# A change to a kernel

A Trainium2 kernel in raw Bass. Each change is traced through the code before it is run; then its result is given, and at the end why.

## The inputs

From the reference program:

~~~python
D_MODEL = 1024
BATCH = 1
SEQ = 512
DEPTH = 1
DEC_BATCH = 8
DEC_SEQ = 16
PAST_LEN = 1024
CHUNK = 64
Q_BLOCK = 128
MLA_HEADS = 8
NOPE_DIM = 64
ROPE_DIM = 32
V_DIM = 64
Q_LORA = 384
KV_LORA = 256
ROPE_THETA = 10000.0
ATTN_SCALE = (NOPE_DIM + ROPE_DIM) ** -0.5
ML_HEADS = 4
ML_DIM = 128
ML_WIDTH = ML_HEADS * ML_DIM
CONV_W = 4
MIX_WIDTH = MLA_HEADS * V_DIM + ML_WIDTH
IN_SIZES = (Q_LORA, KV_LORA, ROPE_DIM, ML_WIDTH, ML_WIDTH, ML_WIDTH, ML_WIDTH, 2 * ML_HEADS)
IN_SPLITS = tuple(int(v) for v in np.cumsum(IN_SIZES)[:-1])
IN_COLS = int(sum(IN_SIZES))
N_EXPERTS = 32
TOP_K = 4
D_FF = 1024
SWIGLU_LIMIT = 7.0
SWIGLU_ALPHA = 1.702
MOE_BLOCK = 128
ALPHA_RES = (2.0 * DEPTH) ** 0.25
BETA_INIT = (8.0 * DEPTH) ** -0.25
EPS = 1e-5
kernel_name = 'mla_mlstm_moe_streaming_step'
~~~

The reference program's inputs, by name, type and shape:

~~~text
x_prompt: float32 [1, 512, 1024]
x_sample: float32 [8, 16, 1024]
c_prompt: float32 [1, 1024]
c_sample: float32 [8, 1024]
cache_ckv: float32 [1, 8, 1024, 256]
cache_kr: float32 [1, 8, 1024, 32]
state_C: float32 [1, 8, 4, 128, 128]
state_n: float32 [1, 8, 4, 128]
state_m: float32 [1, 8, 4]
state_conv: float32 [1, 8, 3, 1024]
w_ada: float32 [1, 1024, 6144]
b_ada: float32 [1, 6144]
w_in: float32 [1, 1024, 2728]
b_if: float32 [1, 8]
conv_w: float32 [1, 4, 1024]
conv_b: float32 [1, 1024]
q_norm_g: float32 [1, 384]
w_uq: float32 [1, 384, 768]
kv_norm_g: float32 [1, 256]
w_uk: float32 [1, 256, 8, 64]
w_uv: float32 [1, 256, 8, 64]
ml_norm_g: float32 [1, 512]
w_o: float32 [1, 1024, 1024]
ln1_g: float32 [1, 1024]
ln1_b: float32 [1, 1024]
router_w: float32 [1, 1024, 32]
router_b: float32 [1, 32]
w_up: float32 [1, 32, 1024, 2048]
b_up: float32 [1, 32, 2048]
w_down: float32 [1, 32, 1024, 1024]
b_down: float32 [1, 32, 1024]
ln2_g: float32 [1, 1024]
ln2_b: float32 [1, 1024]
~~~

## The kernel

This version passes the check below. Parts that the changes do not touch are left out, as marked.

~~~python
import numpy as np
import concourse.bass as bass
from concourse import mybir
F32 = mybir.dt.float32
I32 = mybir.dt.int32
U32 = mybir.dt.uint32
ALU = mybir.AluOpType
ACT = mybir.ActivationFunctionType
AX = mybir.AxisListType
P = 128
D = 1024
KD = D // P
SEQ = 512
DEC_B, DEC_T = 8, 16
PAST = 1024
NT = (SEQ + DEC_B * DEC_T) // P
NP_T = SEQ // P
TOK = NT * P
H, NOPE, ROPE, VD = 8, 64, 32, 64
QK = NOPE + ROPE
Q_LORA, KV_LORA = 384, 256
MH, MD = 4, 128
MW = MH * MD
IN_COLS = Q_LORA + KV_LORA + ROPE + 4 * MW + 2 * MH
ZC = Q_LORA + KV_LORA + ROPE
NE, TOPK, FF = 32, 4, 1024
ATTN_SCALE = float((NOPE + ROPE) ** -0.5)
ALPHA = float(2.0 ** 0.25)
EPS = 1e-5
LIMIT, SW_ALPHA = 7.0, 1.702
NEG = -1e30
CB = 3
# ... lines 33 to 39 stand in the diff
C_IOTA = C_BIND + DEC_B
C_ROPE = C_IOTA + P
C_TOK = C_ROPE + NT * ROPE
NCONST = C_TOK + NT
R_SEL4, R_RESET, R_SELC = 0, MH * P, MH * P + TOK
NROWS = R_SELC + 2 * P
def const_tables():
    c = np.zeros((P, NCONST), np.float32)
    p = np.arange(P)
    c[:, C_ID:C_ID + P] = np.eye(P)
    c[:, C_TRI:C_TRI + P] = p[:, None] < p[None, :]
    c[:, C_ONE:C_ONE + P] = 1.0
    c[:, C_NEGP:C_NEGP + P] = np.where(p[:, None] > p[None, :], NEG, 0)
    same = p[:, None] // DEC_T == p[None, :] // DEC_T
    c[:, C_NEGS:C_NEGS + P] = np.where(same & (p[:, None] <= p[None, :]), 0, NEG)
    c[:, C_NEGA:C_NEGA + P] = np.where((p[:, None] < 64) & (p[None, :] >= 64), NEG, 0)
    c[:, C_BIND:C_BIND + DEC_B] = p[:, None] // DEC_T == np.arange(DEC_B)
    c[:, C_IOTA:C_IOTA + P] = np.arange(P)
    half = ROPE // 2
    inv = np.float32(10000.0) ** (-np.arange(half, dtype=np.float32) / np.float32(half))
    for t in range(NT):
        pos = (t * P + p if t < NP_T else PAST + p % DEC_T).astype(np.float32)
        ang = pos[:, None] * inv
        c[:, C_ROPE + t * ROPE:C_ROPE + t * ROPE + half] = np.cos(ang)
        c[:, C_ROPE + t * ROPE + half:C_ROPE + (t + 1) * ROPE] = np.sin(ang)
        c[:, C_TOK + t] = t * P + p
    r = np.zeros((1 + DEC_B, NROWS), np.float32)
    for h in range(MH):
        r[h, R_SEL4 + h * P:R_SEL4 + (h + 1) * P] = 1.0
    tok = np.arange(TOK)
    r[:, R_RESET:R_RESET + TOK] = np.where(tok < SEQ, tok % P != 0, tok % DEC_T != 0)
    r[0, R_SELC:R_SELC + P] = 1.0
    for b in range(DEC_B):
        r[1 + b, R_SELC + P + b * DEC_T:R_SELC + P + (b + 1) * DEC_T] = 1.0
    return c, r
class Views:
    pass
class Chain:
    def __init__(self, sem):
        self.sem, self.n = sem, 0
    def __call__(self, eng, ins):
        ins.then_inc(self.sem, 1)
        self.n += 1
        eng.wait_ge(self.sem, self.n)
def spread_rows(eng, dst, v, part, n, sem):
    src = v.d_e9[:, part * D:(part + n) * D]
# ... lines 86 to 91 left out
def make_views(nc, ctx):
    v = Views()
    arena = ctx.enter_context(nc.sbuf_tensor("arena", [P, 53100], F32))
    def cut(off, *dims):
        n = int(np.prod(dims))
        assert off + n <= 53100, (off, n)
        ap = arena[:, off:off + n]
        if len(dims) == 1:
            return ap
        names = "abcd"[:len(dims)]
        return ap.rearrange("p (%s) -> p %s" % (" ".join(names), " ".join(names)),
                            **{k: d for k, d in zip(names, dims)})
    v.cut = cut
# ... lines 105 to 114 left out
    v.mix = cut(22764, NT, D)
    v.wuq = cut(48492, 3, H * QK)
    v.wuk = cut(50796, 2, H * NOPE)
    v.wuv = cut(51820, 2, H * VD)
# ... lines 119 to 122 left out
IG, LF, T1, T2, FC, M, A, B = range(8)
# ... lines 124 to 127 left out
def til(ap):
    return ap.rearrange("p (b t) -> p b t", b=NP_T)
def stage_project(nc, I, O, v, s, S):
    x = v.cut(22764, NT, D)
    uT = v.cut(27884, KD, TOK)
    RING = 3
    ring = v.cut(33004, RING, KD, 512)
    xpP = v.cut(45292, 8, SEQ + 3)
    xpS = v.cut(45292 + 8 * (SEQ + 3), 8, DEC_B, DEC_T + 3)
    c9 = v.cut(45292, 2, D)
    m0 = 45292 + 8 * 667
    scT = v.cut(12728, KD, 32)
    ssT = v.cut(m0 + 72, 2, KD, 9)
    cw = v.cut(m0 + 216, KD, 29)
# ... lines 142 to 145 left out
    tail = v.tail = v.cut(m0 + 1456, KD, 27)
    assert m0 + 1456 + 216 <= 52900
    crow = v.cut(27884, D)
    first = [v.cut(4536, KD, D), v.cut(33004 + 4096, KD, D)]
    spare = [v.cut(4536, KD, 512), v.cut(23788, KD, 512)]
    slots = [ring[:, 0], ring[:, 1], ring[:, 2]] + spare
    wg = v.cut(8632, KD, 2 * MH)
# ... lines 153 to 158 left out
    quads = [[first[0][:, :, 0:512], first[0][:, :, 512:], first[1][:, :, 0:512], first[1][:, :, 512:]],
             [first[0][:, :, 0:512], first[0][:, :, 512:], ring[:, 2], spare[1]],
# ... lines 161 to 177 left out
    with nc.Block() as block:
        @block.sync
        def _(sp):
            sp.dma_start(v.const, I["const"]).then_inc(s["const_in"], 16)
            sp.dma_start(v.rows[0:9, :], I["rows"]).then_inc(s["const_in"], 16)
            for h, at in ((0, (3, 1)), (1, (4, 2))):
                for g in range(2):
                    sp.dma_start(first[g][:, 4 * h:4 * h + 4, :], wada[:, 4 * h:4 * h + 4, g * D:(g + 1) * D]
                                 ).then_inc(s["ring_in"][at[g]], 16)
            sp.dma_start(x[:, 0:NP_T, :], I["x_prompt"][0].rearrange("(t p) d -> p t d", p=P)).then_inc(s["x_in"], 16)
            sp.dma_start(x[:, NP_T, :], I["x_sample"].rearrange("b t d -> (b t) d")).then_inc(s["x_in"], 16)
            def load_in(kind):
                dst, slot, _ = where[kind]
                _, a, n = cut_in[[c[0] for c in cut_in].index(kind)]
                sp.dma_start(dst[:, :, 0:n], win[:, :, a:a + n]).then_inc(s["ring_in"][slot], 16)
            def load_ada(n, dst, slot):
                sp.dma_start(dst, wada[:, :, n * 512:(n + 1) * 512]).then_inc(s["ring_in"][slot], 16)
# ... lines 195 to 197 left out
            sp.dma_start(first[0], wada[:, :, 2 * D:3 * D]).then_inc(s["ring_in"][3], 16)
            load_ada(6, ring[:, 2], 2)
            sp.wait_ge(s["xT_acc"], KD + 2)
# ... lines 201 to 280 left out
        def _(pe):
            pe.wait_ge(s["const_in"], 32)
            pe.wait_ge(s["c_silu"], 1)
            for k in range(KD):
# ... lines 285 to 288 left out
            for k in range(KD):
# ... lines 290 to 293 left out
            def quad_half(q, bank, h):
                for k in range(4 * h, 4 * h + 4):
                    for c in range(4):
                        ins = pe.matmul(bank[32 * c:32 * c + 32, :], scT[:, k, :], quads[q][c][:, k, :],
                                        start=(k == 0), stop=(k == KD - 1))
                return ins
            pe.wait_ge(s["ring_in"][3], 16)
            pe.wait_ge(s["ring_in"][1], 16)
            quad_half(0, S[1], 0)
            pe.wait_ge(s["ring_in"][4], 16)
            pe.wait_ge(s["ring_in"][2], 16)
# ... lines 305 to 309 left out
            pe.wait_ge(s["x_in"], 32)
            for k in range(KD):
                if k >= 2:
                    pe.wait_ge(s["uT_out"], k - 1)
                for t in range(NP_T):
                    ins = pe.transpose(S[5 + k % 2][:, t * P:(t + 1) * P], x[:, t, k * P:(k + 1) * P], v.ident)
                ins.then_inc(s["xT_acc"], 1)
            for g in range(2):
                pe.wait_ge(s["cw_ready"], 1) if g == 0 else pe.wait_ge(s["uT_out"], KD - 1)
                for k in range(4):
                    ins = pe.transpose(S[7 - 2 * g][:, k * P:(k + 1) * P],
                                       x[:, NP_T, (4 * g + k) * P:(4 * g + k + 1) * P], v.ident)
                ins.then_inc(s["xT_acc"], 1)
            pe.wait_ge(s["uT_out"], KD + 2)
            for i, (kind, piece, t, (a, b)) in enumerate(accs):
                if i in quad_at:
                    q = quad_at[i]
                    for slot, n in quad_due[q].items():
                        pe.wait_ge(s["ring_in"][slot], n)
# ... lines 329 to 333 left out
                if i == last_acc["g"] + 2:
                    pe.wait_ge(s["gates_ready"], 1)
                    for j in range(2):
                        for tt in range(NT):
                            bank, c = (5 + j, tt * P) if tt < NP_T else (7, j * P)
                            ins = pe.transpose(S[bank][0:4, c:c + P], v.gates[:, tt, 4 * j:4 * j + 4], v.ident)
                    ins.then_inc(s["gate_acc"], 1)
                pe.wait_ge(s["ring_in"][slot], due)
# ... lines 342 to 344 left out
                for k in range(KD):
                    if kind in "qk":
                        ins = pe.matmul(ps[:, 0:b - a], w[:, k, t * P:(t + 1) * P], uT[:, k, a:b],
                                        start=(k == 0), stop=(k == KD - 1))
                    else:
                        ins = pe.matmul(ps[:, 0:b], uT[:, k, t * P:(t + 1) * P], w[:, k, 0:b],
                                        start=(k == 0), stop=(k == KD - 1))
                ins.then_inc(s["proj_acc"], 1)
        @block.vector
        def _(dve):
# ... lines 355 to 360 left out
            dve.tensor_copy(scT[:, :, 0:9], S[0][:, 0:KD * 9].rearrange("p (k n) -> p k n", k=KD)
                            ).then_inc(s["cT_ready"], 1)
            dve.wait_ge(s["head_turned"], 2)
            dve.tensor_copy(cw, S[7][:, 0:KD * 29].rearrange("p (k n) -> p k n", k=KD)).then_inc(s["cw_ready"], 1)
# ... lines 365 to 379 left out
            for k in range(KD):
# ... lines 381 to 383 left out
            for g in range(2):
                dve.wait_ge(s["xT_acc"], KD + 1 + g)
# ... lines 386 to 425 left out
            x1, x2 = v.z[:, :, ZC - 32:ZC - 16], v.z[:, :, ZC - 16:ZC]
            dve.tensor_tensor(rt[:, 0], x1, cos, ALU.mult)
            dve.tensor_tensor(rt[:, 1], x2, sin, ALU.mult)
            dve.tensor_tensor(rt[:, 2], x1, sin, ALU.mult)
            link(dve.tensor_tensor(rt[:, 3], x2, cos, ALU.mult))
            dve.tensor_tensor(x1, rt[:, 0], rt[:, 1], ALU.subtract)
# ... lines 432 to 455 left out
            first, firstI = bat(r(T1, Sm))[:, :, 0:1], bat(r(IG2, Sm))[:, :, 0:1]
            dve.wait_ge(s["m0_in"], 16)
            m0c = seg12(0, slice(4, 12)).unsqueeze(2)
            link(dve.tensor_tensor(first, first, m0c, ALU.add))
            link(dve.tensor_tensor(firstI, firstI, first, ALU.max))
            link(dve.memset(first, NEG))
            link(dve.tensor_tensor_scan(r(M, Sm), r(T1, Sm), r(IG2, Sm), 0.0, ALU.add, ALU.max))
            dve.tensor_tensor(r(A), r(FC), r(M), ALU.subtract)
            dve.tensor_tensor(r(B), r(IG), r(FC), ALU.subtract)
# ... lines 465 to 470 left out
            for i, src, dst in ((0, A, Q2), (1, B, Q3)):
                dve.tensor_tensor(til(r(dst, Pm)), til(r(src, Pm)),
                                  seg12(i, slice(0, 4)).unsqueeze(2).to_broadcast([4, NP_T, P]), ALU.add)
# ... lines 474 to 483 left out
def stage_mlstm(nc, I, O, v, s, S):
# ... lines 485 to 497 left out
    tmp = v.cut(o + 1026, 2, MD + 1)
# ... lines 499 to 512 left out
    crow = v.cut(o + 256, D)
    o += 256 + D
# ... lines 515 to 520 left out
    units = [(t, hh) for t in range(NP_T) for hh in range(MH)] + [(NP_T, hh) for hh in range(MH)]
    NU = len(units)
    with nc.Block() as block:
        @block.sync
        def _(sp):
# ... lines 526 to 535 left out
            sp.dma_start(O["new_ckv_p"][0, 0].rearrange("(t p) n -> p t n", p=P),
                         v.z[:, 0:NP_T, Q_LORA:Q_LORA + KV_LORA]).then_inc(s["out1"], 16)
            sp.dma_start(O["new_ckv_s"][0].rearrange("b t n -> (b t) n"),
                         v.z[:, NP_T, Q_LORA:Q_LORA + KV_LORA]).then_inc(s["out1"], 16)
            sp.dma_start(O["new_kr_p"][0, 0].rearrange("(t p) n -> p t n", p=P),
                         v.z[:, 0:NP_T, ZC - ROPE:ZC]).then_inc(s["out1"], 16)
            sp.dma_start(O["new_kr_s"][0].rearrange("b t n -> (b t) n"), v.z[:, NP_T, ZC - ROPE:ZC]
# ... lines 543 to 550 left out
            sp.wait_ge(s["C_new"], MH * NP_T)
            sp.dma_start(O["new_C_p"][0, 0].rearrange("h d e -> d h e"), C[:, 0:4, 0:MD]).then_inc(s["C_out"], 16)
            sp.wait_ge(s["C_new"], MH * NP_T + MH)
# ... lines 554 to 561 left out
        def _(pool):
            pool.memset(qm, 0.0)
            s["pool"](pool, pool.memset(vm, 0.0))
            for hh in range(MH):
                if hh >= 2:
                    pool.wait_ge(s["num_acc"], MH * NP_T + hh - 1)
                pool.tensor_copy(qm[:, hh % 2, :, 0:DEC_T],
                                 v.qk[:, hh, SEQ:].rearrange("p (b t) -> p b t", b=DEC_B))
                pool.tensor_tensor(vm[:, hh % 2], v.va[:, NP_T, hh, :].unsqueeze(1).to_broadcast([P, DEC_B, MD + 1]),
# ... lines 571 to 573 left out
        def _(act):
# ... lines 575 to 583 left out
            for u, (t, hh) in enumerate(units):
# ... lines 585 to 592 left out
                act.activation(tmp[:, u % 2, :], S[2 + u % 2][:, 129:258], ACT.Copy,
                               scale=colv[:, t, 1, hh:hh + 1]).then_inc(s["tmp_ready"], 1)
        @block.tensor
        def _(pe):
            for k in range(KD):
# ... lines 598 to 605 left out
            for t in range(NT):
                for q, src in enumerate((B, Q2, Q3, NM)):
# ... lines 608 to 610 left out
            def pre(u):
# ... lines 612 to 619 left out
                neg = C_NEGP if t < NP_T else C_NEGS
# ... lines 621 to 623 left out
            def products(u):
# ... lines 625 to 633 left out
                if t < NP_T:
# ... lines 635 to 660 left out
        def _(dve):
# ... lines 662 to 680 left out
            def close(u):
# ... lines 682 to 685 left out
                link(dve.tensor_tensor(nd[:, u % 2, :], b[:, 0:129], tmp[:, u % 2, :], ALU.add))
                if t < NP_T:
# ... lines 688 to 716 left out
def stage_prompt_attention(nc, I, O, v, s, S):
    v.qT = qT = v.cut(15064, H, TOK)
    wuq, wuk, wuv = v.wuq, v.wuk, v.wuv
    kT = v.cut(27884, H, SEQ)
    vP = v.cut(31980, NP_T, H * VD)
    cqT = v.cut(34028, 3, TOK)
    v.ckT = ckT = v.cut(35948, 2, TOK)
    v.ukT = ukT = v.cut(37228, H, KV_LORA)
    qt = v.cut(39276, 2, H, QK)
    Pr = v.cut(40812, 2, SEQ)
    PT = v.cut(41836, 2, NP_T, P)
    v.cache = [v.cut(42860, KD, KV_LORA), v.cut(44908, KD, KV_LORA), v.cut(12504, KD, KV_LORA)]
    v.krc = [v.cut(46956, KD, QK), v.cut(21208, KD, QK), v.cut(20184, KD, QK)]
    rot = v.cut(21976, 4, H, ROPE // 2)
    mx = v.cut(22488, 4, 2)
    v.newk = v.cut(48492, DEC_B, KV_LORA)
    yz = v.cut(20952, D // 4)
# ... lines 734 to 736 left out
    units = [(t, h) for t in range(NP_T) for h in range(H)]
# ... lines 738 to 740 left out
    fill = [("k", h) for h in range(H)] + [("v", t) for t in range(NP_T)]
# ... lines 742 to 744 left out
    with nc.Block() as block:
        @block.sync
        def _(sp):
            sp.wait_ge(s["zeros_ready"], 1)
            sp.dma_start(v.d_y[NE * U:, :].rearrange("(p b) (q d) -> p (b q) d", p=P, q=4),
                         yz.unsqueeze(1).to_broadcast([P, 4 * (MAX_UNITS - NE) * U // P, D // 4])
# ... lines 751 to 759 left out
        def _(pool):
# ... lines 761 to 763 left out
            for t in range(NT):
                pool.wait_ge(s["prep_out"], where[("q", t, 1)] + 1)
                x1, x2 = qt[:, t % 2, :, NOPE:NOPE + 16], qt[:, t % 2, :, NOPE + 16:]
                cos = tab[:, t, 0:16].unsqueeze(1).to_broadcast([P, H, 16])
                sin = tab[:, t, 16:32].unsqueeze(1).to_broadcast([P, H, 16])
                pool.tensor_tensor(rot[:, 0], x1, cos, ALU.mult)
                pool.tensor_tensor(rot[:, 1], x2, sin, ALU.mult)
                pool.tensor_tensor(rot[:, 2], x1, sin, ALU.mult)
                s["pool"](pool, pool.tensor_tensor(rot[:, 3], x2, cos, ALU.mult))
                pool.tensor_tensor(x1, rot[:, 0], rot[:, 1], ALU.subtract)
# ... lines 774 to 856 left out
        def _(act):
            for i, it in enumerate(prep):
# ... lines 859 to 868 left out
                elif it[0] == "ck":
                    act.activation(ckT[:, :, it[1] * P:(it[1] + 1) * P],
                                   ps[:, 0:256].rearrange("p (k n) -> p k n", k=2), ACT.Copy)
                    n = H if it[1] < NP_T else 1
                    dst = kT[NOPE:QK, 0:n, it[1] * P:(it[1] + 1) * P] if it[1] < NP_T else v.krnew[NOPE:QK, :, :]
# ... lines 874 to 912 left out
                t, hh = units[u]
                dve.wait_ge(s["at_exp"], u + 1)
                link(dve.reciprocal(mx[:, 3, u % 2:u % 2 + 1], mx[:, 2, u % 2:u % 2 + 1]))
                dve.wait_ge(s["at_O"], u + 1)
                dve.tensor_scalar(v.mix[:, t, hh * VD:(hh + 1) * VD], S[4 + u % 2][:, 0:VD],
                                  mx[:, 3, u % 2:u % 2 + 1], None, ALU.mult).then_inc(s["at_out"], 1)
            for i in range(NT * MH):
                ins = dve.bn_aggr(mv[:, i, :], st[:, i, :])
            link(ins)
            dve.tensor_scalar(rs[:, 0, :], mv[:, :, 1], EPS, None, ALU.add).then_inc(s["var_ready"], 1)
            dve.wait_ge(s["rs_root"], 1)
            link(dve.reciprocal(rs[:, 0, :], rs[:, 1, :]))
            for t in range(NT):
                for hh in range(MH):
                    i = 4 * t + hh
                    dve.tensor_scalar(hml[:, i, :], hml[:, i, :], mv[:, i, 0:1], rs[:, 0, i:i + 1],
                                      ALU.subtract, ALU.mult)
                link(dve.tensor_tensor(v.so[:, t, :], v.so[:, t, :], gml, ALU.mult))
                dve.tensor_tensor(v.mix[:, t, MW:], hml[:, 4 * t:4 * t + 4, :].rearrange("p h e -> p (h e)"),
                                  v.so[:, t, :], ALU.mult).then_inc(s["ml_ready"], 1)
            maximum(0)
            for u in range(NU + 1):
                if u + 1 < NU:
                    maximum(u + 1)
                if u < NU:
                    dve.wait_ge(s["at_T"], u + 1)
                    if u >= 2:
                        dve.wait_ge(s["at_O"], u - 1)
                    n = (units[u][0] + 1) * P
                    dve.tensor_copy(PT[:, u % 2, 0:units[u][0] + 1, :],
                                    S[2 + u % 2][:, 0:n].rearrange("p (k n) -> p k n", n=P)).then_inc(s["at_PT"], 1)
                if u >= 1:
                    close(u - 1)
def stage_decode_attention(nc, I, O, v, s, S):
    KT = PAST // P
    NK = PAST + DEC_T
    cT = v.cut(27884, 2, PAST)
    kT = v.cut(29932, PAST)
    PT = v.cut(30956, KT + 1, P)
    olT = v.cut(32108, 2, H, DEC_B, DEC_T)
    ol = v.cut(34156, 2, KV_LORA)
    mx = v.cut(34668, 8, 2)
# ... lines 955 to 960 stand in the diff
    with nc.Block() as block:
        @block.sync
        def _(sp):
# ... lines 964 to 969 stand in the diff
                sp.dma_start(v.cache[b % CB], I["cache_ckv"][0, b].rearrange("(k p) n -> p k n", p=P)
                             ).then_inc(s["cache_in"][b % CB], 16)
                sp.dma_start(v.krc[b % CB][:, :, NOPE:], I["cache_kr"][0, b].rearrange("(k p) n -> p k n", p=P)
                             ).then_inc(s["cache_in"][b % CB], 16)
        @block.tensor
        def _(pe):
            n = 0
            for h in range(H):
                for k in range(2):
                    if n >= 4:
                        pe.wait_ge(s["ql_out"], n - 3)
                    pe.matmul(S[n % 4][:, 0:P], ukT[0:NOPE, h, k * P:(k + 1) * P], qT[0:NOPE, h, SEQ:],
                              start=True, stop=True).then_inc(s["ql_acc"], 1)
                    n += 1
            pe.wait_ge(s["ql_out"], n + 1)
            def turn(b, groups):
                slot = b % CB
                if groups[0] == 0:
                    pe.wait_ge(s["cache_in"][slot], 32 * (b // CB + 1))
                for g in groups:
                    if g in (4, 5):
                        pe.wait_ge(s["tr_out_dve"], 2 * b + g - 3)
                    elif g in (2, 3):
                        pe.wait_ge(s["tr_out"], 4 * b + g - 1)
                    elif b >= 1:
                        pe.wait_ge(s["tr_out"], 4 * b + g - 1)
                    bank = S[3 + g % 2]
                    for j in range(4):
                        if g < 4:
                            k, half = (4 * g + j) % KT, (4 * g + j) // KT
                            ins = pe.transpose(bank[:, j * P:(j + 1) * P],
                                               v.cache[slot][:, k, half * P:(half + 1) * P], v.ident)
                        else:
                            ins = pe.transpose(bank[0:QK, j * P:(j + 1) * P],
                                               v.krc[slot][:, 4 * (g - 4) + j, :], v.ident)
                    ins.then_inc(s["tr_acc"], 1)
            def turn_latent(b):
                pe.wait_ge(s["ol_ready"], b + 1)
                for k in range(2):
                    ins = pe.transpose(S[7][:, 256 + k * P:256 + (k + 1) * P], ol[:, b % 2, k * P:(k + 1) * P], v.ident)
                ins.then_inc(s["ol_T"], 1)
            turn(0, range(TG))
            for b in range(B):
# ... lines 1013 to 1027 left out
                if b + 1 < B:
# ... lines 1029 to 1043 left out
                if b == 0:
                    pe.wait_ge(s["new_in"], 16 * B)
# ... lines 1046 to 1056 left out
            turn_latent(B - 1)
            pe.wait_ge(s["ol_out"], B)
            for h in range(H):
# ... lines 1060 to 1064 left out
        def _(act):
# ... lines 1066 to 1079 left out
            for b in range(B):
                if b + 1 < B:
# ... lines 1082 to 1089 left out
                if b + 1 < B:
                    evac(b + 1, (4, 5))
        @block.vector
        def _(dve):
            link = lambda ins: s["dve"](dve, ins)
            n = 0
            for h in range(H):
                for k in range(2):
                    dve.wait_ge(s["ql_acc"], n + 1)
                    dve.tensor_copy(qlT[:, k, :, h, :],
                                    S[n % 4][:, 0:P].rearrange("p (b t) -> p b t", b=B)).then_inc(s["ql_out"], 1)
                    n += 1
            dve.tensor_copy(qr[NOPE:QK].rearrange("p b h t -> p h b t"),
                            qT[NOPE:QK, :, SEQ:].rearrange("p h (b t) -> p h b t", b=B)).then_inc(s["ql_out"], 1)
            def latent_out(b):
                dve.wait_ge(s["ol_T"], b + 1)
                dve.tensor_copy(olT[:, :, :, b, :],
                                S[7][:, 256:512].rearrange("p (k h t) -> p k h t", k=2, h=H)).then_inc(s["ol_out"], 1)
            def evac(b):
                for g in (2, 3):
                    dve.wait_ge(s["tr_acc"], TG * b + g + 1)
                    dve.tensor_copy(cT[:, 1, (g - 2) * 512:(g - 1) * 512], S[3 + g % 2][:, :]
                                    ).then_inc(s["tr_out_dve"], 1)
            evac(0)
            for b in range(B):
                dve.wait_ge(s["d_S"], b + 1)
                for c, w in enumerate((512, 512, DEC_T)):
                    ins = dve.tensor_reduce(mx[:, c, 0:1], S[c][:, 0:w], AX.X, ALU.max)
                link(ins)
                link(dve.tensor_tensor(mx[:, 3, 0:1], mx[:, 0, 0:1], mx[:, 1, 0:1], ALU.max))
                link(dve.tensor_tensor(mx[:, 3, 0:1], mx[:, 3, 0:1], mx[:, 2, 0:1], ALU.max))
                dve.tensor_scalar(mx[:, 4, 0:1], mx[:, 3, 0:1], -ATTN_SCALE, None, ALU.mult).then_inc(s["d_max"], 1)
                if b >= 1:
                    latent_out(b - 1)
                if b + 1 < B:
                    evac(b + 1)
                for g in range(3):
                    dve.wait_ge(s["p_acc"], 3 * b + g + 1)
                    if g < 2:
                        ins = dve.tensor_copy(PT[:, 4 * g:4 * g + 4, :],
                                              S[5 + g % 2][:, :].rearrange("p (k n) -> p k n", n=P))
                    else:
                        ins = dve.tensor_copy(PT[0:DEC_T, KT, :], S[5 + g % 2][0:DEC_T, 0:P])
                    ins.then_inc(s["p_out"], 1)
                dve.wait_ge(s["d_exp"], b + 1)
                link(dve.tensor_tensor(mx[:, 0, 1:2], mx[:, 5, 0:1], mx[:, 6, 0:1], ALU.add))
                link(dve.tensor_tensor(mx[:, 0, 1:2], mx[:, 0, 1:2], mx[:, 7, 0:1], ALU.add))
                link(dve.reciprocal(mx[:, 1, 1:2], mx[:, 0, 1:2]))
                dve.wait_ge(s["d_O"], b + 1)
                dve.tensor_scalar(ol[:, b % 2, :], S[7][:, 0:KV_LORA], mx[:, 1, 1:2], None, ALU.mult
                                  ).then_inc(s["ol_ready"], 1)
            latent_out(B - 1)
# ... lines 1142 to 1158 stand in the diff
    rs = v.cut(o + 34, NT, 2)
    lg = v.cut(o + 44, NT, NE)
    mask = v.cut(o + 204, NT, NE)
    top = v.cut(o + 364, NT, 8)
    topf = v.cut(o + 404, NT, 8)
    ex = v.cut(o + 444, NT, TOPK)
    es = v.cut(o + 464, NT, 2)
    oh = v.cut(o + 474, NT, TOPK, NE)
    assert o + 1114 <= 15064
    cnt = v.cut(21208, 6, NE)
    gs = v.cut(21400, NT, NE)
    slotf = v.cut(21560, NT, TOPK)
    dummy = v.cut(21580, 2, NE)
    v.table = v.cut(2800, TABLE).bitcast(U32)
    split = v.cut(21760, 2, NT, TOPK).bitcast(U32)
    splitf = v.cut(21800, 2, NT, TOPK)
    hotm = v.cut(23712, 4, 4, U)
    hotd = v.cut(24224, 4, TABLE)
    quarter = v.cut(24700, 2)
    quarter_i = v.cut(24704, 1).bitcast(U32)
    nbi = v.cut(22400, NE).bitcast(U32)
    base = v.cut(22432, NT, TOPK, NE)
    v.ohw = v.cut(2480, NT, NE)
    topi = v.cut(21720, NT, 8).bitcast(U32)
    v.slot = v.cut(2700, NT, TOPK).bitcast(U32)
    v.wts = v.cut(2720, NT, TOPK)
    v.cum = v.cut(2740, NE + 1).bitcast(I32)
    iota = v.const[:, C_IOTA:C_IOTA + P]
    ohx = v.cut(23072, NT, TOPK, NE)
    two = lambda b: v.psum[:, b:b + 2, :].rearrange("p a n -> p (a n)")
# ... lines 1189 to 1224 stand in the diff
                for j in range(2):
                    act.wait_ge(s["mT_acc"], 2 * t + j + 1)
                    if t >= 2:
                        act.wait_ge(s["wo_acc"], t - 1)
                    act.activation(mixT[:, t % 2, 4 * j:4 * j + 4, :],
                                   S[j][:, :].rearrange("p (k n) -> p k n", n=P), ACT.Copy).then_inc(s["mT_out"], 1)
            mix_T(0)
            for t in range(NT):
                if t + 1 < NT:
                    mix_T(t + 1)
                act.wait_ge(s["var1"], t + 1)
                act.activation(rs[:, t, 1:2], rs[:, t, 0:1], ACT.Sqrt).then_inc(s["root1"], 1)
                for j in range(2):
                    act.wait_ge(s["uT2_acc"], 2 * t + j + 1)
                    if t >= 2:
                        act.wait_ge(s["lg_acc"], t - 1)
                    act.activation(u2T[:, t % 2, 4 * j:4 * j + 4, :],
                                   S[6 + j][:, :].rearrange("p (k n) -> p k n", n=P), ACT.Copy
                                   ).then_inc(s["uT2_out"], 1)
            for t in range(NT):
                act.wait_ge(s["top_neg"], t + 1)
                act.activation(ex[:, t, :], top[:, t, 0:TOPK], ACT.Exp, bias=es[:, t, 0:1],
                               accum_out=es[:, t, 1:2]).then_inc(s["ex_ready"], 1)
        @block.gpsimd
        def _(pool):
            pool.wait_ge(s["G_in"], 16 * (1 + DEC_B))
            pool.tensor_scalar(G[:, 2], G[:, 2], 1.0, None, ALU.add).then_inc(s["sc2_ready"], 1)
            pool.wait_ge(s["sc2_ready"], 1)
            for t in range(NT - 1):
                who = 0 if t < NP_T else 1
                pool.wait_ge(s["x1_ready"], t + 1)
                if t >= 2:
                    pool.wait_ge(s["u2_out"][t % 2], 16 * (t // 2))
                    pool.wait_ge(s["uT2_acc"], 2 * (t - 1))
                s["pool"](pool, pool.tensor_tensor(u2[:, t % 2], x1[:, t % 2], G[:, 2, who], ALU.mult))
                pool.tensor_tensor(u2[:, t % 2], u2[:, t % 2], G[:, 1, who], ALU.add).then_inc(s["u2_ready"], 1)
            pool.wait_ge(s["wts_ready"], NT)
            pool.wait_ge(s["mask_ready"], NT)
            s["pool"](pool, pool.tensor_tensor(ohx, oh, v.wts.unsqueeze(3).to_broadcast([P, NT, TOPK, NE]), ALU.mult))
            pool.tensor_tensor(ohx[:, :, 0], ohx[:, :, 0], ohx[:, :, 1], ALU.add)
            s["pool"](pool, pool.tensor_tensor(ohx[:, :, 2], ohx[:, :, 2], ohx[:, :, 3], ALU.add))
            pool.tensor_tensor(v.ohw, ohx[:, :, 0], ohx[:, :, 2], ALU.add)
        @block.tensor
        def _(pe):
            def mix_T(t):
                for j in range(2):
# ... lines 1271 to 1275 left out
                    ins.then_inc(s["mT_acc"], 1)
            def project(t):
                pe.wait_ge(s["mT_out"], 2 * t + 2)
                if t == 0:
                    pe.wait_ge(s["wo_in"], 32)
                if t >= 2:
                    pe.wait_ge(s["wo_read"], t - 1)
                for n in range(2):
                    for k in range(KD):
                        ins = pe.matmul(S[2 + 2 * (t % 2) + n][:, :], mixT[:, t % 2, k, :], wo[:, n, k, :],
                                        start=(k == 0), stop=(k == KD - 1))
                ins.then_inc(s["wo_acc"], 1)
            def router(t):
                pe.wait_ge(s["u2_ready"], t + 1)
                for j in range(2):
                    if t:
                        pe.wait_ge(s["lg_read"], t) if j == 0 else pe.wait_ge(s["uT2_out"], 2 * t)
                    for k in range(4):
                        ins = pe.transpose(S[6 + j][:, k * P:(k + 1) * P],
                                           u2[:, t % 2, (4 * j + k) * P:(4 * j + k + 1) * P], v.ident)
                    ins.then_inc(s["uT2_acc"], 1)
                pe.wait_ge(s["uT2_out"], 2 * t + 2)
                if t == 0:
                    pe.wait_ge(s["rw_in"], 32)
                for k in range(KD):
                    ins = pe.matmul(S[6][:, 0:NE], u2T[:, t % 2, k, :], rw[:, k, :], start=(k == 0), stop=(k == KD - 1))
                ins.then_inc(s["lg_acc"], 1)
            mix_T(0)
            for t in range(NT):
                if t + 1 < NT:
                    mix_T(t + 1)
                project(t)
                if t >= 1:
                    router(t - 1)
            router(NT - 1)
            pe.wait_ge(s["mask_ready"], NT)
            for t in range(NT):
                for tt in range(t):
                    pe.matmul(S[0][:, t * NE:(t + 1) * NE], v.ones, mask[:, tt, :], start=(tt == 0), stop=False)
                pe.matmul(S[0][:, t * NE:(t + 1) * NE], v.const[:, C_TRI:C_TRI + P], mask[:, t, :],
                          start=(t == 0), stop=True)
            for t in range(NT):
                ins = pe.matmul(S[1][:, 0:NE], v.ones, mask[:, t, :], start=(t == 0), stop=(t == NT - 1))
            ins.then_inc(s["pos_acc"], 1)
            for i in range(NT * TOPK):
                pe.wait_ge(s["hot_ready"], i + 1)
                ins = pe.matmul(S[2][:, 0:TABLE], hotm[:, i % 4].rearrange("p c u -> p (c u)"), hotd[:, i % 4, :],
                                start=(i == 0), stop=(i == NT * TOPK - 1))
                ins.then_inc(s["hot_acc"], 1)
        @block.vector
        def _(dve):
            link = lambda ins: s["dve"](dve, ins)
            dve.wait_ge(s["x2_in"], 64)
            dve.wait_ge(s["G_in"], 16 * (1 + DEC_B))
# ... lines 1330 to 1336 stand in the diff
                for j in range(2):
                    ins = dve.bn_stats(bn[:, t % 2, j, :], x[:, t, j * 512:(j + 1) * 512])
                link(ins)
                link(dve.bn_aggr(mv[:, t, :], bn[:, t % 2]))
                dve.tensor_scalar(rs[:, t, 0:1], mv[:, t, 1:2], EPS, None, ALU.add).then_inc(s["var1"], 1)
                dve.wait_ge(s["root1"], t + 1)
                link(dve.reciprocal(rs[:, t, 0:1], rs[:, t, 1:2]))
                if t >= 2:
                    dve.wait_ge(s["x1_out"][t % 2], 16 * (t // 2))
                    dve.wait_ge(s["u2_ready"], t - 1)
                xo = x1[:, t % 2]
                link(dve.tensor_scalar(xo, x[:, t], mv[:, t, 0:1], rs[:, t, 0:1], ALU.subtract, ALU.mult))
                link(dve.tensor_tensor(xo, xo, ln[:, 0], ALU.mult))
                dve.tensor_tensor(xo, xo, ln[:, 1], ALU.add).then_inc(s["x1_ready"], 1)
                if t == NT - 1:
                    dve.wait_ge(s["x1_ready"], NT)
                    dve.wait_ge(s["sc2_ready"], 1)
                    dve.wait_ge(s["u2_ready"], NT - 1)
                    dve.wait_ge(s["u2_out"][t % 2], 16 * (t // 2))
                    dve.wait_ge(s["uT2_acc"], 2 * (t - 1))
                    link(dve.tensor_tensor(u2[:, t % 2], xo, G[:, 2, who], ALU.mult))
                    dve.tensor_tensor(u2[:, t % 2], u2[:, t % 2], G[:, 1, who], ALU.add).then_inc(s["u2_ready"], 1)
            def choose(t):
                dve.wait_ge(s["lg_acc"], t + 1)
                dve.tensor_tensor(lg[:, t, :], S[6][:, 0:NE], rb, ALU.add).then_inc(s["lg_read"], 1)
                dve.wait_ge(s["lg_read"], t + 1)
                link(dve.max(top[:, t, :], lg[:, t, :]))
                dve.tensor_scalar(es[:, t, 0:1], top[:, t, 0:1], -1.0, None, ALU.mult).then_inc(s["top_neg"], 1)
                link(dve.max_index(topi[:, t, :], top[:, t, :], lg[:, t, :]))
                link(dve.tensor_copy(topf[:, t, :], topi[:, t, :]))
                link(dve.tensor_tensor(oh[:, t], iota[:, 0:NE].unsqueeze(1).to_broadcast([P, TOPK, NE]),
                                       topf[:, t, 0:TOPK].unsqueeze(2).to_broadcast([P, TOPK, NE]), ALU.is_equal))
                dve.tensor_tensor(dummy[:, 0], oh[:, t, 0], oh[:, t, 1], ALU.add)
                link(dve.tensor_tensor(dummy[:, 1], oh[:, t, 2], oh[:, t, 3], ALU.add))
                dve.tensor_tensor(mask[:, t, :], dummy[:, 0], dummy[:, 1], ALU.add).then_inc(s["mask_ready"], 1)
                dve.wait_ge(s["mask_ready"], t + 1)
            for t in range(NT):
                norm(t)
                if t >= 1:
                    choose(t - 1)
            choose(NT - 1)
            for t in range(NT):
                dve.wait_ge(s["ex_ready"], t + 1)
# ... lines 1380 to 1419 left out
def stage_experts(nc, I, O, v, s, S):
    up = [[v.cut(RING_AT[par][q], 2, 2, FF) for q in range(4)] for par in range(2)]
    down = [[v.cut(RING_AT[par][4 + h], 4, D) for h in range(2)] for par in range(2)]
    xg = v.cut(128, 2 * P)
    xT = v.cut(384, KD, U)
# ... lines 1425 to 1432 left out
    v.x1_res, v.gate2, v.bdown = v.cut(3000, NT, D), v.cut(8120, 1, 2, D), v.cut(10168, D)
    v.ln2 = v.cut(39864, 2, D)
# ... lines 1435 to 1442 left out
    with nc.Block() as block:
        @block.sync
        def _(sp):
            def load_up(e, par, q):
                sp.dma_start(up[par][q].rearrange("p k g n -> p k (g n)"),
                             w_up[bass.ds(e, 1), :, q].rearrange("e p k n -> p (e k) n")
                             ).then_inc(s["ring_in"][6 * par + q], 16)
            def load_down(e, par, h):
                sp.dma_start(down[par][h], w_down[bass.ds(e, 1), :, h].rearrange("e p n d -> p (e n) d")
                             ).then_inc(s["ring_in"][6 * par + 4 + h], 16)
            def load_bias(e, par):
                for c in range(C4):
                    sp.dma_start(bu[par][c * U:(c + 1) * U],
                                 b_up[bass.ds(e, 1), :, c, :].rearrange("e g n -> (e g) n").partition_broadcast(U)
                                 ).then_inc(s["bias_in"][par], 16)
            def step(e, par, done):
                for q in range(4):
                    sp.wait_ge(s["up_done"], done * 4 + q)
                    load_up(e, par, q)
                    if q == 0:
                        sp.wait_ge(s["hid_ready"], done * 2)
                        load_bias(e, par)
                for h in range(2):
                    sp.wait_ge(s["down_done"], done * 2 + h)
                    load_down(e, par, h)
# ... lines 1468 to 1525 left out
        def _(pe):
# ... lines 1527 to 1533 left out
            def up_step(par, q, h, bank):
                for k in range(2):
                    for c in range(C4):
                        ins = pe.matmul(bank[c * U:(c + 1) * U, 0:256].rearrange("p (g n) -> p g n", g=2),
                                        xT[:, 2 * q + k, :],
                                        up[par][q][:, k, :, c * 256 + h * P:c * 256 + (h + 1) * P],
                                        start=(q == 0 and k == 0), stop=(q == 3 and k == 1))
                return ins
            def down_part(par, h):
                for n in range(4):
                    for c in range(C4):
                        ins = pe.matmul(Y[c * U:(c + 1) * U, 0:256], hidT[:, h, n * U:(n + 1) * U],
                                        down[par][h][:, n, c * 256:(c + 1) * 256],
                                        start=(h == 0 and n == 0), stop=(h == 1 and n == 3))
                ins.then_inc(s["down_done"], 1)
            def unit(b, i, par):
                def loaded(g):
                    pe.wait_ge(s["ring_in"][6 * par + g], i * 16 + (16 + RING_USED[6 * par + g]))
                pe.wait_ge(s["xT_ready"], b + 1)
                for q in range(4):
                    loaded(q)
                    ins = up_step(par, q, 0, UPA)
                ins.then_inc(s["up_acc"], 1)
                for q in range(4):
                    up_step(par, q, 1, UPB).then_inc(s["up_done"], 1)
# ... lines 1559 to 1563 left out
                down_part(par, 0)
# ... lines 1565 to 1569 left out
                down_part(par, 1)
# ... lines 1571 to 1575 left out
            with pe.Fori(0, NE // 2) as i:
                for par in range(2):
                    lo, hi = cum(pe, i * 2 + par), cum(pe, i * 2 + par + 1)
                    with pe.Fori(lo, hi) as b:
                        unit(b, i, par)
        @block.vector
        def _(dve):
            def half(b, par, h, bank):
                dve.tensor_tensor(pre, bank[:, 0:256].rearrange("p (g n) -> p g n", g=2),
                                  bu[par][:, :, h * P:(h + 1) * P], ALU.add).then_inc(s["h_sum"], 1)
# ... lines 1586 to 1593 left out
            with dve.Fori(0, NE // 2) as i:
                for par in range(2):
                    lo, hi = cum(dve, i * 2 + par), cum(dve, i * 2 + par + 1)
                    with dve.Fori(lo, hi) as b:
                        dve.wait_ge(s["bias_in"][par], i * 64 + 64)
                        dve.wait_ge(s["up_acc"], b + 1)
                        half(b, par, 0, UPA)
                        dve.wait_ge(s["up_done"], b * 4 + 7)
                        half(b, par, 1, UPB)
def stage_combine(nc, I, O, v, s, S):
    x1, G, ln = v.x1_res, v.gate2[:, 0], v.ln2
    BUF = 3
    yg = v.cut(27576, BUF * TOPK, D)
    f = v.cut(21432, 2, D)
# ... lines 1608 to 1612 left out
    with nc.Block() as block:
        @block.sync
        def _(sp):
            for t in range(NT):
                sp.wait_ge(s["fin_ready"], t + 1) if t < NT - 1 else sp.wait_ge(s["norm2"], NT)
                if t < NP_T:
                    sp.dma_start(O["y_prompt"][0, t * P:(t + 1) * P, :], x1[:, t]).then_inc(s["fin_out"], 16)
                else:
                    sp.dma_start(O["y_sample"].rearrange("b t d -> (b t) d"), x1[:, t]).then_inc(s["fin_out"], 16)
            sp.wait_ge(s["fin_out"], 16 * NT)
        @block.gpsimd
        def _(pool):
# ... lines 1625 to 1632 left out
            for t in range(NT - 1):
                pool.wait_ge(s["norm2"], t + 1)
                s["pool"](pool, pool.tensor_tensor(x1[:, t], x1[:, t], ln[:, 0], ALU.mult))
                pool.tensor_tensor(x1[:, t], x1[:, t], ln[:, 1], ALU.add).then_inc(s["fin_ready"], 1)
# ... lines 1637 to 1667 left out
        def _(dve):
# ... lines 1669 to 1674 left out
            for t in range(NT):
                who = 0 if t < NP_T else 1
# ... lines 1677 to 1682 left out
                link(dve.scalar_tensor_tensor(x1[:, t], x1[:, t], ALPHA, a, ALU.mult, ALU.add))
                for j in range(2):
                    ins = dve.bn_stats(bn[:, t % 2, j, :], x1[:, t, j * 512:(j + 1) * 512])
# ... lines 1686 to 1690 left out
                ins = dve.tensor_scalar(x1[:, t], x1[:, t], mv[:, t, 0:1], rs[:, t, 0:1], ALU.subtract, ALU.mult)
# ... lines 1692 to 1694 left out
            link(dve.tensor_tensor(x1[:, NT - 1], x1[:, NT - 1], ln[:, 0], ALU.mult))
            dve.tensor_tensor(x1[:, NT - 1], x1[:, NT - 1], ln[:, 1], ALU.add).then_inc(s["norm2"], 1)
SEMS = """head_turned rows_turned rows_moved tr_out_dve G_in zeros_ready masked dg_ready gated C_out ml_ready gates_ready const_in crow_in c_in c_sig c_silu
bada_in x_in gq_in cT_ready cw_ready ada_acc ada_out xT_acc uT_out proj_acc proj_out pad_ready
# ... lines 1699 to 1701 left out
at_O at_max new_in d_O ql_out ql_acc tr_out tr_acc d_exp d_S p_out p_acc ol_ready ol_T ol_out datt_acc d_max
wo_in x1_ready u2_ready x2_in rw_in mT_acc mT_out wo_acc wo_read var1 root1 uT2_acc uT2_out lg_acc lg_read
# ... lines 1704 to 1707 left out
INPUTS = ("x_prompt x_sample c_prompt c_sample cache_ckv cache_kr state_C state_n state_m state_conv w_ada b_ada "
          "w_in b_if conv_w conv_b q_norm_g w_uq kv_norm_g w_uk w_uv ml_norm_g w_o ln1_g ln1_b router_w router_b "
          "w_up b_up w_down b_down ln2_g ln2_b").split()
OUTPUTS = {
    "y_prompt": (1, SEQ, D), "y_sample": (DEC_B, DEC_T, D),
# ... lines 1713 to 1718 left out
def build(nc, I, O):
    from contextlib import ExitStack
    with ExitStack() as ctx:
        s = {n: ctx.enter_context(nc.semaphore(n)) for n in SEMS}
        s["ring_in"] = [ctx.enter_context(nc.semaphore("ring_in%d" % i)) for i in range(12)]
# ... lines 1724 to 1726 left out
        s["x1_out"] = [ctx.enter_context(nc.semaphore("x1_out%d" % i)) for i in range(2)]
        s["u2_out"] = [ctx.enter_context(nc.semaphore("u2_out%d" % i)) for i in range(2)]
# ... lines 1729 to 1732 left out
        S = [v.psum[:, i, :] for i in range(8)]
        v.d_x1 = nc.dram_tensor("d_x1", (TOK, D), F32, kind="Internal").ap()
        v.d_u2 = nc.dram_tensor("d_u2", (TOK, D), F32, kind="Internal").ap()
        v.d_e9 = nc.dram_tensor("d_e9", (9, 6 * D), F32, kind="Internal").ap()
        v.d_y = nc.dram_tensor("d_y", (MAX_UNITS * U, D), F32, kind="Internal").ap()
# ... lines 1738 to 1750 left out
    I = {n[3:]: nc.dram_tensor(n, a.shape, F32, kind="ExternalInput").ap()
                           for n, a in arrays.items()}
# ... lines 1753 to 1757 left out
~~~

## The check

Each version is built for the chip and then run in the instruction-level simulator with its race detector on. The run must end, and the outputs must be finite and agree with the reference within bounds. A version can fail by a data race, a semaphore race, a deadlock, NaN or inf, wrong values, a read of memory that it has not written, or a refusal by the build. The simulator fills memory that was never written with NaN and refuses most reads of bytes that still belong to an earlier tile. The race detector takes semaphore waits and drains, with what follows from them, as order. Queue order serves between TensorE's matmuls and transposes, except in the row-tile case below; on another engine it does not order a compute instruction's write after an earlier compute instruction's read, whatever the distance. It also counts as data races, when nothing orders them, two engines on one PSUM bank and 32-partition quadrant, reads included; two matmuls from different row tiles of one tiling mode into one bank and quadrant; and two Pool instructions in which different Q7 cores both read or both write the same 16 partitions, the cores being counted from each operand's start partition. A wait on an engine's compute instruction covers its earlier compute instructions. Most reads of SBUF or PSUM bytes last written under another tensor's name are refused, padding included.

## Change 1, to the kernel above

~~~diff
--- before.py
+++ after.py
@@ -33,7 +33,7 @@
 U = 32
 MAX_UNITS = NE + TOK * TOPK // U
 TABLE = MAX_UNITS + 2
-RING_AT = [[3000, 7096, 27576, 31672, 35768, 39864], [43960, 48056, 11192, 15288, 19384, 23480]]
+RING_AT = [[31672, 27576, 3000, 7096, 35768, 39864], [43960, 48056, 11192, 15288, 19384, 23480]]
 RING_USED = [64, 64, 48, 64, 48] + [0] * 7
 C_ID, C_TRI, C_ONE, C_NEGP, C_NEGS, C_NEGA = (i * P for i in range(6))
 C_BIND = 6 * P
@@ -955,6 +955,7 @@
     qlT = v.cut(39276, 2, DEC_B, H, DEC_T)
     Pr = v.cut(41324, NK)
     qr = v.cut(34684, DEC_B, H, DEC_T)
+    v.wo, v.x_in = v.cut(3000, 2, KD, 512), v.cut(15064, NT, D)
     newk, krnew, ckT, qT, ukT, wuv = v.newk, v.krnew, v.ckT, v.qT, v.ukT, v.wuv
     B = DEC_B
     TG = 6
@@ -964,6 +965,15 @@
             for b in range(B):
                 sp.dma_start(newk[0:DEC_T, b, :],
                              v.z[b * DEC_T:(b + 1) * DEC_T, NP_T, Q_LORA:Q_LORA + KV_LORA]).then_inc(s["new_in"], 16)
+            w_o = I["w_o"][0]
+            sp.dma_start(v.wo[:, 0], w_o[:, 0:512].rearrange("(k p) n -> p k n", p=P)).then_inc(s["wo_in"], 16)
+            sp.wait_ge(s["new_in"], 16 * B)
+            sp.dma_start(v.wo[:, 1], w_o[:, 512:].rearrange("(k p) n -> p k n", p=P)).then_inc(s["wo_in"], 16)
+            sp.wait_ge(s["ql_acc"], 2 * H)
+            sp.wait_ge(s["ql_out"], 2 * H + 1)
+            sp.dma_start(v.x_in[:, 0:NP_T, :], I["x_prompt"][0].rearrange("(t p) d -> p t d", p=P)
+                         ).then_inc(s["x2_in"], 16)
+            sp.dma_start(v.x_in[:, NP_T, :], I["x_sample"].rearrange("b t d -> (b t) d")).then_inc(s["x2_in"], 16)
             sp.wait_ge(s["yz_out"], 16)
             for b in range(CB, B):
                 sp.wait_ge(s["d_O"], b - CB + 1)
@@ -1142,17 +1152,16 @@
             dve.wait_ge(s["datt_acc"], 1)
             dve.tensor_copy(v.mix[:, NP_T, 0:H * VD], S[0][:, :])
 def stage_output_router(nc, I, O, v, s, S):
-    wo = v.cut(27884, 2, KD, 512)
-    x = v.cut(36076, NT, D)
+    wo, x = v.wo, v.x_in
     G = v.cut(41196, 3, 2, D)
     ln = v.cut(49388, 2, D)
     mixT = v.cut(47340, 2, KD, P)
     u2T = v.cut(11192, 2, KD, P)
     rw = v.cut(13240, KD, NE)
     rb = v.cut(13496, NE)
-    u2 = v.cut(15064, 2, D)
-    x1 = v.cut(17112, 2, D)
-    tmp = v.cut(19160, 2, D)
+    u2 = v.cut(36076, 2, D)
+    x1 = v.cut(38124, 2, D)
+    tm = v.cut(51436, D)
     o = 13528
     bn = v.cut(o, 2, 2, 6)
     mv = v.cut(o + 24, NT, 2)
@@ -1189,36 +1198,35 @@
     with nc.Block() as block:
         @block.sync
         def _(sp):
-            for j in range(2):
-                sp.dma_start(wo[:, j], I["w_o"][0][:, j * 512:(j + 1) * 512].rearrange("(k p) n -> p k n", p=P)
-                             ).then_inc(s["wo_in"], 16)
             spread_rows(sp, G, v, 2, 3, s["G_in"])
-            sp.dma_start(x[:, 0:NP_T, :], I["x_prompt"][0].rearrange("(t p) d -> p t d", p=P)).then_inc(s["x2_in"], 16)
-            sp.dma_start(x[:, NP_T, :], I["x_sample"].rearrange("b t d -> (b t) d")).then_inc(s["x2_in"], 16)
             sp.dma_start(ln[:, 0], bcast_rows(I["ln1_g"][0], P)).then_inc(s["x2_in"], 16)
             sp.dma_start(ln[:, 1], bcast_rows(I["ln1_b"][0], P)).then_inc(s["x2_in"], 16)
             sp.dma_start(rw, I["router_w"][0].rearrange("(k p) n -> p k n", p=P)).then_inc(s["rw_in"], 16)
             sp.dma_start(rb, bcast_rows(I["router_b"][0], P)).then_inc(s["rw_in"], 16)
             first_up = lambda e, q: I["w_up"][0, e].rearrange("(q k p) n -> q p k n", k=2, p=P)[q]
             first_down = lambda e, h: I["w_down"][0, e].rearrange("(n h p) d -> h p n d", h=2, p=P)[h]
-            for q in range(2):
+            def first(q):
                 sp.dma_start(v.cut(RING_AT[0][q], 2, 2 * FF), first_up(0, q)).then_inc(s["ring_in"][q], 16)
-            for t in range(NT):
+            first(0)
+            for t in range(NT):
+                if t == NT - 2:
+                    sp.wait_ge(s["mT_acc"], 2 * NT)
+                    first(1)
                 if t == NT - 1:
                     sp.wait_ge(s["wo_acc"], NT)
-                    for q in range(2, 4):
-                        sp.dma_start(v.cut(RING_AT[0][q], 2, 2 * FF), first_up(0, q)).then_inc(s["ring_in"][q], 16)
+                    first(2)
+                    first(3)
                 sp.wait_ge(s["x1_ready"], t + 1)
                 sp.dma_start(v.d_x1[t * P:(t + 1) * P, :], x1[:, t % 2]).then_inc(s["x1_out"][t % 2], 16)
                 sp.wait_ge(s["u2_ready"], t + 1)
                 sp.dma_start(v.d_u2[t * P:(t + 1) * P, :], u2[:, t % 2]).then_inc(s["u2_out"][t % 2], 16)
+            for par, n in ((0, (NT + 1) // 2), (1, NT // 2)):
+                sp.wait_ge(s["x1_out"][par], 16 * n)
+                sp.wait_ge(s["u2_out"][par], 16 * n)
             for h in range(2):
                 sp.dma_start(v.cut(RING_AT[0][4 + h], 4, D), first_down(0, h)).then_inc(s["ring_in"][4 + h], 16)
             for q in range(2):
                 sp.dma_start(v.cut(RING_AT[1][q], 2, 2 * FF), first_up(1, q)).then_inc(s["ring_in"][6 + q], 16)
-            for par, n in ((0, (NT + 1) // 2), (1, NT // 2)):
-                sp.wait_ge(s["x1_out"][par], 16 * n)
-                sp.wait_ge(s["u2_out"][par], 16 * n)
         @block.scalar
         def _(act):
             def mix_T(t):
@@ -1330,7 +1338,6 @@
             def norm(t):
                 who = 0 if t < NP_T else 1
                 dve.wait_ge(s["wo_acc"], t + 1)
-                tm = tmp[:, t % 2]
                 dve.tensor_tensor(tm, two(2 + 2 * (t % 2)), G[:, 0, who], ALU.mult).then_inc(s["wo_read"], 1)
                 dve.wait_ge(s["wo_read"], t + 1)
                 link(dve.scalar_tensor_tensor(x[:, t], x[:, t], ALPHA, tm, ALU.mult, ALU.add))
~~~

### Trace

1. The diff, hunk by hunk.
 - `RING_AT[0]` becomes q0 31672, q1 27576, q2 3000, q3 7096. The down slots stay at 35768 and 39864, and parity 1 is unchanged.
 - Decode attention names `v.wo` (3000) and `v.x_in` (15064).
 - Decode SP loads `wo` halves on `wo_in` and x on `x2_in`, with waits on `new_in`, `ql_acc`, `ql_out`.
 - Output stage: `wo, x` come from `v`. `u2` moves to 36076, `x1` to 38124, and the two-deep `tmp` becomes one `tm` at 51436.
 - Output SP: the wo and x loads go, the q loads are placed at three points, and the `x1_out`/`u2_out` waits move ahead of the down and parity-1 loads.
 - DVE `norm`: the line `tm = tmp[:, t % 2]` goes.

2. Extents in words.
 - wo is 2·8·512 = 8192, so 3000..11192. x_in is 5·1024, so 15064..20184.
 - u2 is 36076..38124: slot 0 is 36076..37100 and slot 1 is 37100..38124.
 - x1 is 38124..40172, G 41196..47340, mixT 47340..49388, ln 49388..51436, tm 51436..52460. The arena has 53100. Nothing overlaps among these, and u2T starts at 11192, where wo ends.

3. Does x_in overwrite a live qT in decode attention? `v.qT` is 8·640 = 5120 words at 15064, exactly the same bytes. Its printed decode readers are the 16 ql matmuls and the DVE copy into `qr`. SP waits `ql_acc` ≥ 2·8 = 16 and `ql_out` ≥ 17. There are 16 evacuations plus the `qr` copy, making 17. Both readers are covered. `krc[2]` starts at 20184, just past the end.

4. Does wo at 3000..11192 hit live data in decode? The placement of `v.z` and others is in left-out lines 105 to 114. The second half waits `new_in` ≥ 128, which covers the eight `newk` reads of `v.z`. The first half has no wait. The printed lines do not decide this place.

5. Semaphore totals. `x2_in` gets 16·2 in decode and 16·2 for ln, and DVE waits 64. `wo_in` gets 32, and PE waits 32. `ring_in[0..3]` still get one load each in this stage, so the `RING_USED` bookkeeping keeps its counts. The totals agree.

6. Is single-buffered `tm` safe? norm(t) writes `tm` with the increment on `wo_read`, waits for it, and reads it in the linked `scalar_tensor_tensor`. The `link` waits for completion before anything later, so norm(t+1) writes after that read. Slot reuse is ordered on one engine by a semaphore.

7. Early ring loads.
 - `first(0)` writes 31672..35768. The old wo was there; in the new layout mix ends at 27884 and u2 starts at 36076. Decode's cT, kT, PT and olT belong to the finished previous block.
 - `first(1)` writes 27576..31672 and overlaps the last 308 words of mix. SP waits `mT_acc` ≥ 10, which is the last transpose of `mix_T(4)`. Routing tables placed over mix end below 24706.
 - `first(2)` and `first(3)` write 3000..11192 over wo. SP waits `wo_acc` ≥ 5, the end of project(4), the last reader of wo.

8. Can the new `mT_acc` wait at t = 3 lock up? SP has by then stored tiles 0, 1 and 2. PE reaches mix_T(4) after router(1), which needs u2_ready 2. norm(2) and norm(3) need `x1_out` of tiles 0 and 1, already issued. At t = 4, `wo_acc` ≥ 5 needs project(4), thus wo_read 3, `mT_out` 10 and router(2); norm(4) needs x1_out[0] ≥ 32, from tiles 0 and 2. None of these needs the stores of tiles 3 or 4 that SP holds back, so no cycle shows in the printed waits.

9. Down loads. `first_down(0, 0)` writes 35768..35768 + 4·1024 = 39864. That covers both u2 slots and most of x1. The second writes 39864..43960: the tail of x1 and part of G. Which accesses of those bytes are ordered before?
 - The DMA reads of x1 and u2: SP waits x1_out and u2_out at 48 (parity 0, three stores) and 32 (parity 1, two). Covered.
 - DVE and Pool reads of x1 and G: SP has waited `u2_ready` ≥ 5, whose last increment is on the final DVE add. Covered, because norm(4) itself waited u2_ready 4 from Pool.
 - PE reads of u2: `pe.transpose(S[6 + j]..., u2[:, t % 2, ...], v.ident)` in router(t). This is a third reader.

10. Is router(4) ordered before the down load? Router(4) starts after `u2_ready` ≥ 5, the same event that frees SP to store u2. It also waits `lg_read` ≥ 4, which needs choose(3) on DVE, and choose(3) is issued after norm(4). Its transposes read 36076..37100 and signal `uT2_acc` 9 and 10. After `u2_ready` 5, SP waits only `x1_out` and `u2_out`, which DMA stores raise. Nothing SP waits for depends on `uT2_acc` 9 or 10. PE's read and SP's write of 36076..37100 are unordered.

11. Router(3), slot 1, 37100..38124: PE issues it after project(4), so `wo_acc` ≥ 5 does not cover it. norm(4) waits `uT2_acc` ≥ 2·(4−1) = 6, which is router(2) only. So `uT2_acc` 7 and 8 are not behind `u2_ready` 5 either. A second pair of the same kind stands here.

12. Was that already so in the old layout? There u2 lay at 15064..17112 and x1 at 17112. The down slot covered x at 36076, whose final reader is norm(4) before `x1_ready` 5. In the old RING_AT no load in this stage touched 15064..19160. The missing order is new with the move of u2.

13. Parity-1 loads: 43960..48056 covers G (its last reads are behind `u2_ready` 5, as in step 9) and mixT (read by project(4), behind `wo_acc` 5), and 48056..52152 covers mixT, ln and tm, these three finished before `x1_ready` 5. These are ordered.

14. Experts stage: the q addresses are permuted within the same set. `v.x1_res` at 3000..8120 now lies over q2 and part of q3. The loads that fill it and their waits are in left-out lines, so this stays undecided.

15. Weighing. The missing edge between router(3)/router(4) transposes of u2 and the DMA write into 35768..39864 exists on every schedule, since no wait chain joins them. On a run, the u2 store takes about 2 µs, while router(4) still has to pass choose(3) and eight transposes, so real overlap is also plausible; corrupted logits for the last tile could follow, but the race comes first. The step 4 and 14 places are only possible faults. The forecast is a data race in the arena between TensorE's read of u2 and SP's down-weight load.

Verdict before the run: it fails with a data race (chance of passing: 5 in 100).

### Result

The version failed with a data race.

~~~text
RaceCondition: Single-core race (core 0)
WRITE(arena) without proper synchronization with prior op READ(arena) which is PE instruction #1709, but this WRITE is only synchronized with PE instructions through #1700. The current op is SDMA packets on HWDGE queue of SP (qSPDynamicHW) engines 0,1,2,3,4,5,6,7,8,9,10,11,12,13,14,15 (#112 on engine 0).
Prior Instruction I-4878 :  PE Matmult wait:S[lg_read]>=4 out=[dt.float32@psum_set+3072:[[4096, 128], [1, 128]]] in=[dt.float32@arena_set:[[53100, 128], [1, 128]], dt.float32@arena_set+36076:[[53100, 128], [1, 128]]] start_tensor_calc=True stop_tensor_calc=True is_transpose=True tile_size=(128, 128) tile_position=(0, 0) 
Current Instruction I-4547 :  SP DMACopy wait:S[u2_out1]>=32 out=[dt.float32@arena_set+35768:[[53100, 128], [1024, 4], [1, 1024]]] in=[dt.float32@in_w_down_set:[[1024, 128], [262144, 4], [1, 1024]]] queue=qSPDynamicHW mode=Copy oob_is_err=True cce_op=AluOpType.bypass single_packet=False ant_dge_precooked=True  update:S[ring_in4]+=16
~~~

## Trying a fix

Step 10 found it: the read is `router(4)`'s first transpose, PE #1709 at 36076, waiting `lg_read` 4; the write is `first_down(0, 0)` at 35768, after `u2_out1` 32. Order reaches only #1700. A `uT2_acc` 10 wait covers every transpose of `u2`, without moving a tile.

~~~diff
--- before.py
+++ after.py
@@ -1224,4 +1224,5 @@
                 sp.wait_ge(s["x1_out"][par], 16 * n)
                 sp.wait_ge(s["u2_out"][par], 16 * n)
+            sp.wait_ge(s["uT2_acc"], 2 * NT)
             for h in range(2):
                 sp.dma_start(v.cut(RING_AT[0][4 + h], 4, D), first_down(0, h)).then_inc(s["ring_in"][4 + h], 16)
~~~

Each of five `router` calls raises `uT2_acc` twice, so 10 follows the last transpose of both `u2` slots. `router(4)` needs `u2_ready` 5, `lg_read` 4 and `uT2_out` 8, none of which needs the SP loads held behind the new wait, so no deadlock is expected. No bytes or load counts change. The remaining risk is the experts stage, where `v.x1_res` at 3000 now shares bytes with `q2` and `q3` and its filling lines are not printed. Chance of passing: 82 in 100.

The patched version passed the check.

The pass confirms that no data race or deadlock remains in the simulator; the patched version was not run on a chip. The wait cures the fault. It also holds the second down load and both parity-1 loads, none of which touches `u2`, behind `router(4)`'s transposes, so that possible overlap is given up. Only `first_down(0, 0)` needs the wait: issuing the other three before it would keep the overlap, untested.

## Why change 1 failed

The deciding rule is the check's: waits and what follows from them give order, and a wait on a DMA store's completion covers the store and what is ordered before it, not `router(4)` on PE, which reads the same tile from the same `u2_ready` 5 on. Before the change `u2` lay outside every load of this stage, so its last reader needed no wait. The Trainium skill's overview agrees that unsynchronised engines sharing memory are a real hazard. A chip could compute wrong logits for the last tile; not run.

The trace in hindsight. The forecast before the run was right, by the real cause: step 10 found the reported pair. Step 11 is false: "`uT2_acc` 7 and 8 are not behind `u2_ready` 5 either". `norm(4)` also waits `root1` 5. ACT issues that square root after the t = 3 copies, which wait `uT2_acc` 7 and 8, so `router(3)` is ordered. Step 15 repeats the slip with "router(3)/router(4)"; of the two, just `router(4)` is unordered. Steps 4 and 14 rested on left-out lines; the patched version's pass settles both for the check, without any wait added there.

To carry over. When a buffer moves under a later DMA load, list every engine that reads or writes it and follow each wait chain, indirect ones through other engines included, to the last access; a wait on the buffer's own store covers that reader and what is ordered before it, not another reader that may run beside it.
